# A change to a kernel

A Trainium2 kernel in raw Bass. Each change is traced through the code before it is run; then its result is given, and at the end why.

## The inputs

From the reference program:

~~~python
D_MODEL = 1024
BATCH = 1
SEQ = 256
DEPTH = 2
N_A = DEPTH // 2
N_B = DEPTH - N_A
H_A = 16
NOPE_A = 64
ROPE_A = 32
V_A = 64
Q_LORA = 768
KV_LORA = 256
WIDTH_A = H_A * V_A
QBLOCK = 128
H_B = 16
HD_B = 64
WIDTH_B = H_B * HD_B
MOBA_BLOCK = 256
MOBA_TOPK = 3
QCHUNK = 8
THETA = 10000.0
LN_EPS = 1e-5
RMS_EPS = 1e-6
ALPHA = (2 * DEPTH) ** 0.25
BETA = (8 * DEPTH) ** (-0.25)
DEPTH_2 = 1
EPS = 1e-6
GRID_W = 64
D_MIX = D_MODEL
GLA_HEADS = 4
GLA_DK = 64
GLA_DV = 128
GLA_KEY_WIDTH = GLA_HEADS * GLA_DK
GLA_WIDTH = GLA_HEADS * GLA_DV
GLA_GATE_RANK = 16
GLA_GATE_NORM = 16.0
GLA_CHUNK = 64
ATT_HEADS = 8
ATT_KV_HEADS = 2
ATT_HEAD_DIM = 64
ATT_WIDTH = ATT_HEADS * ATT_HEAD_DIM
ATT_KV_WIDTH = ATT_KV_HEADS * ATT_HEAD_DIM
Q_BLOCK = 128
ROPE_THETA = 10000.0
N_GROUPS = 8
EXPERTS_PER_GROUP = 8
N_EXPERTS = N_GROUPS * EXPERTS_PER_GROUP
TOP_K = 2
D_EXPERT = 512
MOE_BLOCK = 128
D_IN = 2336
_drawn_inputs = setup_inputs
def setup_inputs(seed=0):
    out = dict(first_inputs(seed))
    for name, value in second_inputs(seed + 1).items():
        if name != "x":
            out[name + "_2"] = value
    return out
def setup_inputs(seed=0):
    import zlib
    import numpy as np
    out = dict(_drawn_inputs(seed))
    spreads = {}
    factors = {'mla_q_norm': 8.0,
     'mla_kv_norm': 8.0,
     'gla_up_fwd_bias_2': 3.324,
     'gla_up_bwd_bias_2': 2.951,
     'gla_out_gain_2': 6.815,
     'q_norm_gain_2': 3.028,
     'k_norm_gain_2': 4.171,
     'att_out_gain_2': 3.177,
     'norm2_gain_2': 2.891,
     'b_group_2': 6.954,
     'b_expert_2': 8.0,
     'final_gain_2': 2.834}
    for name, (base, spread) in spreads.items():
        noise = np.random.default_rng([zlib.crc32(name.encode()), seed]).standard_normal(out[name].shape)
        drawn = base * np.exp(spread * noise) if base else spread * noise
        out[name] = __import__('jax').numpy.asarray(drawn.astype(out[name].dtype))
    for name, factor in factors.items():
        out[name] = (out[name] * factor).astype(out[name].dtype)
    return out
~~~

## The kernel

This version passes the check below. Parts that the changes do not touch are left out, as marked.

~~~python
from contextlib import ExitStack
import numpy as np
import concourse.bass as bass
from concourse import mybir
ALU = mybir.AluOpType
ACT = mybir.ActivationFunctionType
AX = mybir.AxisListType
F32 = mybir.dt.float32
F32R = mybir.dt.float32r
BF16 = mybir.dt.bfloat16
I32 = mybir.dt.int32
P = 128
D = 1024
SEQ = 256
TILES = SEQ // P
KD = D // P
# ... lines 17 to 20 left out
HD = 64
# ... lines 22 to 25 left out
RMS_EPS = 1e-6
GH, GDK, GDV = 4, 64, 128
GW = GH * GDK
CHUNK = 64
NCHUNK = SEQ // CHUNK
QH, KVH = 8, 2
NG, EPG = 8, 8
NE = NG * EPG
FE = 512
SLOTS = 32
GROUP = 4
# ... lines 37 to 39 left out
RING = 6
FRONT = 4
FRONT_SLOT = (4, 0, 2, 3)
SLOT = 4096
LAG = 2
BLOCKS = (
# ... lines 46 to 70 left out
def block_of(job):
    name, b, _ = job
    first = min(i for i, x in enumerate(BLOCKS) if x[0] == name)
# ... lines 74 to 87 left out
GATE_TURNED_AT = {7: 0, 11: 1, 15: 2}
KV_ORDER = [(way, step) for step in range(SEQ // 64 - 1) for way in range(2)]
RSQRT = {}
_at = 0
# ... lines 92 to 98 stand in the diff
GAIN_N1, GAIN_MIX, GAIN_N2, GAIN_ROWS = 0, 8, 16, 24
def shape_constants():
    f = np.float32
    tok = np.arange(SEQ, dtype=f)
# ... lines 103 to 118 left out
    src, dst = i[:, None], i[None, :]
# ... lines 120 to 138 left out
    at, out = 0, {}
# ... lines 140 to 143 left out
def build(nc, t):
    where, const_cols = const_layout()
    with ExitStack() as ctx:
        def sb(name, shape, dt=F32):
            return ctx.enter_context(nc.sbuf_tensor(name, shape, dt))
        def sem(name):
            return ctx.enter_context(nc.semaphore(name))
        bank = [ctx.enter_context(nc.psum_tensor(f"bank{i}", [P, 512], F32)) for i in range(8)]
# ... lines 152 to 164 left out
        ring = sb("ring", [P, RING, SLOT])
        ring_lo = shared("ring_lo", [P, RING, SLOT], ring_at)
        consts = sb("consts", [P, const_cols])
        res = sb("res", [P, TILES, D])
# ... lines 169 to 171 left out
        expert_area = nc.alloc_sbuf_tensor_at("expert_area", [P, KD * SEQ], F32, offset=xt_at)
        spare_at = aligned()
        spare = sb("spare", [P, 2, SLOT])
        def within_spare(name, shape, at, dt=F32):
# ... lines 176 to 187 left out
        wide = sb("wide", [P, TILES, D])
# ... lines 189 to 192 left out
        early_down = nc.alloc_sbuf_tensor_at("early_down", [P, SLOT], F32, offset=val_at)
# ... lines 194 to 206 left out
        small = sb("small", [P, 512])
# ... lines 208 to 211 left out
        rstd = sb("rstd", [P, RSQRT_COLS])
# ... lines 213 to 219 left out
        def const(name):
            a, n = where[name]
            return consts[:, a:a + n]
# ... lines 223 to 248 left out
        final_row = tmp[:, 1, :]
# ... lines 250 to 257 left out
        hidden_t = unused[:, 1024:1152]
# ... lines 259 to 261 left out
        top1, best1, top1_negative, top2, best2, ratio = (small[:, a:a + 2] for a in (168, 170, 172, 174, 176, 178))
        share, share1, share2 = (small[:, a:a + 2] for a in (180, 182, 184))
        logits = small[:, 0:2 * (NG + NE)].rearrange("p (t n) -> p t n", t=TILES)
        routing = tmp[:, 0, :].rearrange("p (t n) -> p t n", t=TILES)
        g_work, g_low = routing[:, :, 0:NG], routing[:, :, NG:2 * NG]
        work1, hot1, second, work2, chosen, part2 = (routing[:, :, a:a + NE] for a in (16, 80, 144, 208, 272, 336))
        q_scale = small[:, 192:194]
        logit_bank = bank[6:8]
        ranks_in = [bank[6][:, P:P + NE], bank[2][:, 0:NE]]
        counts_in = bank[3][:, 0:NE]
        routed = wide.rearrange("p t (c k) -> p t c k", c=KD)
        last_weighted = tmp[:, 0, 0:4 * P].rearrange("p (e t s) -> p e t s", e=2, t=TILES)
# ... lines 274 to 279 stand in the diff
        x_landed = [sem(f"x_landed{i}") for i in range(3)]
        warm_set = sem("warm_set")
        first_chunk_hi = sem("first_chunk_hi")
        first_chunk_split = sem("first_chunk_split")
# ... lines 284 to 291 left out
        row_landed = sem("row_landed")
# ... lines 293 to 354 left out
        first_gate_up_landed = [sem(f"first_gate_up_landed{i}") for i in range(GROUP)]
        first_down_landed = [sem(f"first_down_landed{i}") for i in range(GROUP)]
        first_part_used = sem("first_part_used")
        second_gate_up_landed = [sem(f"second_gate_up_landed{i}") for i in range(GROUP)]
        second_down_landed = [sem(f"second_down_landed{i}") for i in range(GROUP)]
# ... lines 360 to 368 left out
        hidden_ready = sem("hidden_ready")
        hidden_t_ready = sem("hidden_t_ready")
        down_in_psum = sem("down_in_psum")
# ... lines 372 to 377 stand in the diff
        final_begun = sem("final_begun")
        final_in_psum = sem("final_in_psum")
        final_squared = sem("final_squared")
        row_multiplied = sem("row_multiplied")
        out_ready_act = sem("out_ready_act")
        sum_in_psum = sem("sum_in_psum")
        res_kept = sem("res_kept")
        gates_ready = sem("gates_ready")
        act_chain = sem("act_chain")
        dve_chain = sem("dve_chain")
        out_ready = sem("out_ready")
        out_stored = sem("out_stored")
# ... lines 390 to 470 left out
        def _(sp):
            sp.dma_start(consts[:, 0:P], t["consts"][:, 0:P]).then_inc(ident_landed, 16)
            x_rows = t["x"].rearrange("b (t p) d -> p (b t) d", p=P)
            w_rows = t["mla_w_in"][0][:, 0:512].rearrange("(c p) n -> p c n", p=P)
            for i in range(4):
                if i < 3:
                    part = (slice(0, 256), slice(256, 512), slice(512, D))[i]
                    sp.dma_start(res[:, :, part], x_rows[:, :, part]).then_inc(x_landed[i], 16)
                sp.dma_start(quarter_of(i)[0].rearrange("p (c n) -> p c n", c=2),
                             w_rows[:, 2 * i:2 * i + 2, :]).then_inc(quarter_signal(i), 16)
            def load_small():
                for at, src in ((slice(0, Q_LORA), t["mla_q_norm"]), (slice(Q_LORA, D), t["mla_kv_norm"])):
                    sp.dma_start(latent_row[:, at], src.to_broadcast([P, src.shape[1]])).then_inc(latent_row_landed, 16)
                rows = ((GAIN_N1, t["norm1_gain_2"], 8),
# ... lines 485 to 490 left out
                for dst, src in ((router_b[:, 0:NG], t["b_group_2"]), (router_b[:, NG:], t["b_expert_2"]),
                                 (head_gain[:, 0:HD], t["q_norm_gain_2"]), (head_gain[:, HD:], t["k_norm_gain_2"])):
                    sp.dma_start(dst, src.to_broadcast([P, src.shape[1]])).then_inc(small_landed, 16)
                sp.dma_start(pick_gain[:], t["norm2_gain_2"][0].rearrange("(p c) -> p c", c=KD)).then_inc(
# ... lines 495 to 503 left out
            for b, (name, kc, first, n) in enumerate(BLOCKS):
# ... lines 505 to 510 left out
                dst = ring[:, slot_of(b), 0:kc * n].rearrange("p (c n) -> p c n", c=kc)
                sp.dma_start(dst, src).then_inc(block_landed[b % FRONT], 16)
                if b == 13:
                    load_router()
                if b == 2:
                    load_small()
                    sp.dma_start(consts[:, P:], t["consts"][:, P:]).then_inc(consts_landed, 16)
            def gate_or_up(name, e, dst, signal):
                src = t[name][0, bass.ds(e, 1)].rearrange("e (p c) f -> p (e c f)", c=KD)
                sp.dma_start(dst, src).then_inc(signal, 16)
            def down(e, dst, signal):
                src = t["w_down_2"][0, bass.ds(e, 1)].rearrange("e (p k) n -> p (e k n)", k=4)
                sp.dma_start(dst, src).then_inc(signal, 16)
# ... lines 524 to 533 left out
            def down_taken(count):
                return lambda: sp.wait_ge(down_in_psum, count)
            def load_further_experts(first, rounds, before=0):
                with sp.Fori(0, rounds) as r:
                    for i in range(GROUP):
                        taken = before + first + GROUP * r + (GROUP - 1 + i)
                        load_expert(GROUP * r + (first + GROUP + i), i % 2, hidden_taken(taken), down_taken(taken))
            def load_last_expert():
# ... lines 542 to 558 stand in the diff
                down(1, ring[:, 5, :], first_down_landed[1])
                projected("w_in_2", 4)
                gate_or_up("w_up_2", 0, ring[:, 1, :], first_gate_up_landed[0])
                down(0, ring[:, 2, :], first_down_landed[0])
                sp.wait_ge(decay_in_psum, 2)
                sp.wait_ge(gqa_ready, 2)
                gate_or_up("w_up_2", 3, spare[:, 1, :], first_gate_up_landed[3])
                sp.wait_ge(gla_intra, 2)
                down(2, early_down[:], first_down_landed[2])
                gate_or_up("w_up_2", 1, extra[:, 1, :], first_gate_up_landed[1])
# ... lines 569 to 588 left out
            for part in range(4):
# ... lines 590 to 594 left out
                for k, name in enumerate(("w_gate_2", "w_up_2")):
                    sp.dma_start(ring[:, k, at], t[name][0, 4].rearrange("(p c) f -> p (c f)", c=KD)[:, at]).then_inc(
# ... lines 597 to 617 left out
            for e in range(9, 3 * GROUP):
                load_expert(e, e % 2, hidden_taken(e - 1), down_taken(e - 1))
            load_further_experts(2 * GROUP, ROUNDS - 4)
            for i in range(GROUP - 1):
                e = NE - GROUP + i
                load_expert(e, i % 2, hidden_taken(e - 1), down_taken(e - 1))
            load_last_expert()
            sp.wait_ge(routing_ready, 1)
            most = sp.value_load(largest[0:1, 0:1], min_val=0, max_val=SEQ)
            with sp.If(most > SLOTS):
                with sp.Fori(1, PASSES) as p:
# ... lines 629 to 638 stand in the diff
            def scale_gla_heads(r, n):
                pool.wait_ge(rsqrt_done, n + 1)
                for tile in range(TILES):
                    o = wide[:, tile, 0:512]
# ... lines 643 to 656 left out
            def zero_other_heads():
                pool.wait_ge(proj_in_psum, JOB["moba_w_in", 0, 1] + 1)
                pairs = q_b.rearrange("p (c two) s -> p c two s", two=2)
                for odd in range(2):
                    rows = slice(HD * (1 - odd), HD * (2 - odd))
                    nc.gpsimd.memset(pairs[rows, :, odd, :], 0.0).then_inc(q_b_zeroed, 1)
# ... lines 663 to 673 left out
            for name, (n, a, w) in RSQRT.items():
# ... lines 675 to 679 left out
                nc.gpsimd.tensor_tensor(rstd[:, a:a + w], var[:, a:a + w], power[:, 0:w], ALU.pow).then_inc(
# ... lines 681 to 688 left out
        def _(act):
            def split_first(i):
                w, _, hi = quarter_of(i)
                act.wait_ge(quarter_signal(i), 16)
                if i == 0:
                    nc.scalar.copy(hi[:, 0:512], w[:, 0:512]).then_inc(first_chunk_hi, 1)
                    nc.scalar.copy(hi[:, 512:1024], w[:, 512:1024]).then_inc(hi_ready, 1)
                else:
                    nc.scalar.copy(hi, w).then_inc(hi_ready, 1)
            def split_second(i):
                w, _, hi = quarter_of(i, 1)
                act.wait_ge(second_quarter_signal(i), 16)
                nc.scalar.copy(hi, w).then_inc(hi_ready, 1)
            def turned_hi(i):
                act.wait_ge(tr_in_psum, i + 1)
                nc.scalar.copy(first_part(xt_hi, i), turned_part(i)).then_inc(x_hi_drained, 1)
# ... lines 705 to 712 left out
            def load_row(dst, src, signal):
                act.dma_start(dst, src.rearrange("(a n) -> a n", a=1).to_broadcast([P, src.shape[0]])).then_inc(
                    signal, 16)
# ... lines 716 to 721 left out
            def squares(src, column, spare=tmp[:, 0, :]):
                return nc.scalar.activation(spare[:, 0:src.shape[-1]], src, ACT.Square,
                                            accum_out=small[:, column:column + 1])
            chain = [0]
            def link(ins):
                chain[0] += 1
                ins.then_inc(act_chain, 1)
                act.wait_ge(act_chain, chain[0])
            def split_hi(b, piece, chunks=range(4)):
                k, w, _, hi = piece_of(b, piece)
# ... lines 732 to 930 left out
            def norm1(tile):
                n, a, _ = RSQRT[f"norm1t{tile}"]
                act.wait_ge(rsqrt_done, n + 1)
                return rstd[:, a:a + 1]
            def take_att(b, tile):
                r = norm1(tile)
                src = start_job(("w_in_2", b, tile))
                if b == 0:
                    nc.scalar.mul(z_in[:, tile, :], src[:, 0:32], r)
                    nc.scalar.mul(att_q[:, tile, 0:384], src[:, 32:416], r).then_inc(proj_in_sbuf, 1)
                else:
                    nc.scalar.mul(att_q[:, tile, 384:512], src[:, 0:128], r)
                    nc.scalar.mul(att_kv[:, tile, :], src[:, 128:384], r).then_inc(proj_in_sbuf, 1)
# ... lines 944 to 954 left out
            for tile in range(TILES):
# ... lines 956 to 959 left out
                nc.scalar.activation(log, log, ACT.Ln, bias=const("ones")[:, 0:1]).then_inc(decay_log, 1)
            for tile in range(TILES):
# ... lines 962 to 964 left out
                nc.scalar.mul(gla_qk[:, tile, GW:512], src[:, GW:512], norm1(tile)).then_inc(proj_in_sbuf, 1)
            for tile in range(TILES):
# ... lines 967 to 979 left out
                nc.scalar.mul(val[:, tile, 0:512], src[:], norm1(tile)).then_inc(proj_in_sbuf, 1)
# ... lines 981 to 987 left out
            for tile in range(TILES):
                act.wait_ge(gla_intra, tile + 1)
                o = wide[:, tile, 0:512].rearrange("p (a o e) -> p a o e", a=2, o=2)
                for odd in range(2):
                    src = gla_bank[tile][odd][:, 0:256].rearrange("p (a e) -> p a e", a=2)
                    nc.scalar.copy(o[:, :, odd, :], src).then_inc(gla_copied, 1)
            softmax_groups()
            act.wait_ge(gla_gated, 2)
            for tile in range(TILES):
                act.wait_ge(proj_in_sbuf, JOB["w_out_2", 1, tile] + 1)
                squares(res[:, tile, :], 186 + tile, unused).then_inc(sumsq_done, 1)
                n, a, _ = RSQRT[f"norm2t{tile}"]
                act.wait_ge(rsqrt_done, n + 1)
                nc.scalar.mul(routed[:, tile].rearrange("p c k -> p k c"),
                              res[:, tile, :].rearrange("p (k c) -> p k c", c=KD), rstd[:, a:a + 1]).then_inc(
# ... lines 1003 to 1009 left out
            def silu_gate(n, i):
                act.wait_ge(hidden_in_psum, GROUP * n + (i + 1))
                nc.scalar.activation(act_g, hidden_in[:, 0:P], ACT.Silu).then_inc(silu_done, 1)
            def drain_down(n, i):
                act.wait_ge(down_in_psum, GROUP * n + (i + 1))
                nc.scalar.copy(expert_out[SLOTS * i:SLOTS * i + SLOTS, 0:256], down_in[0:32, :])
                nc.scalar.copy(expert_out[SLOTS * i:SLOTS * i + SLOTS, 256:512],
                               down_in[32:64, :]).then_inc(down_drained_act, 1)
            def expert_rounds(rounds, base):
                with act.Fori(0, rounds) as r:
                    for i in range(GROUP):
                        silu_gate(base + r, i)
                        drain_down(base + r, i)
# ... lines 1023 to 1054 stand in the diff
            def link(ins):
                chain[0] += 1
                ins.then_inc(dve_chain, 1)
                dve.wait_ge(dve_chain, chain[0])
            def rsqrt(name):
                n, a, w = RSQRT[name]
                dve.wait_ge(rsqrt_done, n + 1)
                return rstd[:, a:a + w]
            def ask(name, ins):
                ins.then_inc(rsqrt_asked, 1)
            def variances(name):
                n, a, w = RSQRT[name]
                return var[:, a:a + w]
            tr = [0]
            def drain(dst, gain=None, rows=P, width=512):
# ... lines 1070 to 1075 left out
                else:
                    blocks = width // P
                    ins = nc.vector.tensor_tensor(dst, src, gain.rearrange("p (c a) -> p c a", a=1).to_broadcast(
# ... lines 1079 to 1148 left out
            for k in range(2):
                g = head_gain[:, HD * k:HD * k + HD]
                pairs = g.rearrange("p (d two) -> p d two", two=2)
                scale = HD ** -0.5 if k == 0 else 1.0
                for tile in range(TILES):
# ... lines 1154 to 1156 left out
                    for x in range(2):
                        dst = rope_g[:, 2 * k + 1, at].rearrange("p (d two) -> p d two", two=2)[:, :, x]
# ... lines 1159 to 1469 left out
                    link(rope_b(x, tile, heads, rope_g[:, k, at], rope_g[:, k + 1, at], "pairs", 0))
# ... lines 1471 to 1502 left out
            def mask_scores(tile):
# ... lines 1504 to 1506 left out
                for way in range(2):
                    mask = const("cum_fwd" if way == 0 else "cum_bwd")[:, P:2 * P].bitcast(I32)
                    for odd in range(2):
                        dst = (masked, masked_back)[way][:, tile, :].rearrange("p (a o s) -> p a o s", a=2, o=2)[:, :, odd, :]
# ... lines 1511 to 1565 left out
            def choose(tile):
# ... lines 1567 to 1570 left out
                nc.vector.scalar_tensor_tensor(logits[:, tile, :], logit_bank[tile][:, 0:NG + NE], r, router_b[:],
                                               ALU.mult, ALU.add).then_inc(logits_taken, 1)
# ... lines 1573 to 1592 left out
                nc.vector.scalar_tensor_tensor(chosen[:, tile, :], work2[:, tile, :], best2[:, at], hot1[:, tile, :],
                                               ALU.is_equal, ALU.add).then_inc(mask_ready, 1)
# ... lines 1595 to 1600 left out
            def onehot_of(r, tile):
                nc.vector.tensor_tensor(
                    onehot[:, tile, :].rearrange("p (e s) -> p e s", e=GROUP),
                    const("iota").rearrange("p (e s) -> p e s", e=1).to_broadcast([P, GROUP, SLOTS]),
                    rank[:, tile, bass.ds(GROUP * r, GROUP)].rearrange("p (e s) -> p e s", s=1).to_broadcast(
                        [P, GROUP, SLOTS]), ALU.is_equal).then_inc(onehot_ready, 1)
# ... lines 1607 to 1644 left out
            def hidden_of(x):
                dve.wait_ge(silu_done, x + 1)
                gate_up = [a.rearrange("p (q k) -> p k q", k=4) for a in (act_g, hidden_in[:, P:2 * P])]
                nc.vector.tensor_tensor(hidden.rearrange("p (k q) -> p k q", k=4), *gate_up, ALU.mult).then_inc(
                    hidden_ready, 1)
                dve.wait_ge(hidden_ready, x + 1)
                nc.vector.transpose(hidden_t, hidden).then_inc(hidden_t_ready, 1)
            def drain_down(n, i):
                dve.wait_ge(down_in_psum, GROUP * n + i + 1)
                nc.vector.tensor_copy(expert_out[SLOTS * i:SLOTS * i + SLOTS, 512:768], down_in[64:96, :])
                nc.vector.tensor_copy(expert_out[SLOTS * i:SLOTS * i + SLOTS, 768:1024],
                                      down_in[96:128, :]).then_inc(down_drained_dve, 1)
            def expert_round(r, n, following=True, taken=False):
# ... lines 1658 to 1660 left out
                if following:
                    dve.wait_ge(onehot_ready, 3 * n + 3)
                    onehots(r + 1)
                take_back(n)
# ... lines 1665 to 1670 stand in the diff
                for e in range(2):
                    slots = slice(P - SLOTS * (2 - e), P - SLOTS * (1 - e))
                    for tile in range(TILES):
                        last = nc.vector.tensor_copy(
                            last_weighted[:, e, tile, :].rearrange("p (j s) -> p j s", j=4),
                            weighted[:, tile, slots].rearrange("p (j s) -> p j s", j=1).to_broadcast([P, 4, SLOTS]))
# ... lines 1677 to 1679 left out
                for i in range(GROUP):
                    hidden_of(GROUP * n + i)
                    if i == 0:
                        dve.wait_ge(last_back_in_psum, 1)
# ... lines 1684 to 1692 stand in the diff
            nc.vector.tensor_copy(largest[:], small[:, 190:191]).then_inc(routing_ready, 1)
            dve.wait_ge(gates_exp, 2)
            link(nc.vector.scalar_tensor_tensor(share, ratio, 1.0, g_sum, ALU.add, ALU.mult))
            link(nc.vector.reciprocal(share1, share))
            link(nc.vector.tensor_tensor(share2, share1, ratio, ALU.mult))
# ... lines 1698 to 1701 left out
            link(last)
# ... lines 1703 to 1714 left out
            with dve.If(most > SLOTS):
                dve.wait_ge(final_in_psum, TILES)
                with dve.Fori(1, PASSES) as p:
                    dve.wait_ge(onehot_ready, 3 * ROUNDS * p)
                    nc.vector.tensor_scalar(rank[:], rank[:], -float(SLOTS), None, ALU.add).then_inc(rank_moved, 1)
                    dve.wait_ge(rank_moved, p)
                    onehots(0)
                    with dve.Fori(0, ROUNDS - 1) as r:
# ... lines 1723 to 1753 stand in the diff
            def transposes(blocks):
                n = tr[0]
                if n >= 2:
                    pe.wait_ge(tr_in_sbuf, n - 1)
                for i, x in enumerate(blocks):
                    rows, cols = x.shape[0], x.shape[-1]
                    last = nc.tensor.transpose(tr_bank[n % 2][0:cols, P * i:P * i + rows], x, ident[0:rows, 0:rows])
# ... lines 1761 to 1765 left out
            def project(job, between=()):
# ... lines 1767 to 1769 left out
                _, kc, _, width = BLOCKS[b]
# ... lines 1771 to 1782 left out
            def project_piece(job, piece, chunks=range(4)):
                n = JOB[job]
                tile, b = job[2], block_of(job)
                k, _, lo, hi = piece_of(b, piece)
                per = BLOCKS[b][1] // 2
                lo, hi = (a.rearrange("p (c n) -> p c n", c=per) for a in (lo, hi))
                dst = proj_bank[n % 2][:, 0:BLOCKS[b][3]]
# ... lines 1790 to 1804 left out
            def project_keys(part, tile):
                n = JOB["mla_w_ukv", part, tile]
                k, _, lo, hi = piece_of(block_of(("mla_w_ukv", 0, 0)), part // 2)
# ... lines 1808 to 1829 left out
            def attention_pairs(kind, scores, values, last_job, beside):
                def score(p):
                    h, tile = heads_of(p)
                    keys, dst = keys_of(tile), pair_bank(p)
# ... lines 1834 to 1838 left out
                    for j in range(2):
                        lhs, rhs = scores(h + j, tile, keys)
                        last = nc.tensor.matmul(dst[:, keys * j:keys * j + keys], lhs, rhs, start=(j == 0), stop=(j == 1),
                                                skip_group_check=True)
# ... lines 1843 to 2141 left out
            for tile in range(TILES):
                for h in range(GH):
                    pair, odd = h // 2, h % 2
                    rows = slice(GDK * odd, GDK * odd + GDK)
                    for j in range(2):
                        chunk = 2 * tile + j
                        ways = [(0, chunk - 1)] * (chunk > 0) + [(1, NCHUNK - 2 - chunk)] * (chunk < NCHUNK - 1)
                        for k, (way, step) in enumerate(ways):
                            nc.tensor.matmul(gla_bank[tile][odd][CHUNK * j:CHUNK * j + CHUNK, GDV * pair:GDV * pair + GDV],
# ... lines 2151 to 2153 left out
                                             skip_group_check=True)
            for tile in range(TILES):
                for h in range(GH):
                    pair, odd = h // 2, h % 2
                    last = nc.tensor.matmul(gla_bank[tile][odd][:, GDV * pair:GDV * pair + GDV], masked[:, tile, P * h:P * h + P],
                                            val[:, tile, GDV * h:GDV * h + GDV], start=False, stop=True,
                                            skip_group_check=True)
# ... lines 2161 to 2196 left out
            def pick_first(tile):
                pe.wait_ge(onehot_ready, tile + 1)
                pe.wait_ge(routed_ready, tile + 1)
                for c in range(KD):
                    last = nc.tensor.matmul(bank[c // 4][:, P * (c % 4):P * (c % 4) + P], routed[:, tile, c, :],
                                            onehot[:, tile, :], start=(tile == 0 and c % 4 == 0), stop=(tile == TILES - 1),
                                            skip_group_check=True)
# ... lines 2204 to 2212 left out
            nc.tensor.matmul(ranks_in[1], const("ones"), chosen[:, 0, :], start=True, stop=False, skip_group_check=True)
# ... lines 2214 to 2219 left out
            nc.tensor.matmul(ranks_in[1], const("tri"), chosen[:, 1, :], start=False, stop=True,
                             skip_group_check=True).then_inc(ranks_in_psum, 1)
            for tile in range(TILES):
                last = nc.tensor.matmul(counts_in, const("ones"), chosen[:, tile, :], start=(tile == 0),
                                        stop=(tile == 1))
# ... lines 2225 to 2252 left out
            def down(down_w, chunks):
                w = down_w if isinstance(down_w, list) else [down_w[:, D * k:D * k + D] for k in range(4)]
                for k in chunks:
                    for j in range(4):
                        last = nc.tensor.matmul(down_in[SLOTS * j:SLOTS * j + SLOTS, :],
                                                hidden_t[:, SLOTS * k:SLOTS * k + SLOTS],
                                                w[k][:, 256 * j:256 * j + 256], start=(k == 0), stop=(k == 3))
                if k == 3:
                    last.then_inc(down_in_psum, 1)
            def down_drained(x):
                pe.wait_ge(down_drained_act, x)
                pe.wait_ge(down_drained_dve, x)
# ... lines 2265 to 2276 left out
            def expert(n, i, fixed=None, unsignalled=0):
                x = GROUP * n + i
                gate_up, down_w = gate_up_of(fixed, i), down_of(fixed, i)
# ... lines 2280 to 2299 left out
                if i:
                    down_drained(x)
                down(down_w, range(4))
            def expert_round(n, fixed=None, unsignalled=0):
# ... lines 2304 to 2307 left out
                for i in range(GROUP):
                    expert(n, i, fixed, unsignalled)
                pe.wait_ge(back_ready, n + 1)
                down_drained(GROUP * n + GROUP)
                for k in range(4):
                    tile, half = k // 2, k % 2
# ... lines 2314 to 2319 stand in the diff
                pe.wait_ge(last_weighted_ready, 1)
                for e in range(2):
                    for tile in range(TILES):
# ... lines 2323 to 2328 stand in the diff
                rows = slice(0, SLOTS * 2)
                for tile in range(TILES):
                    for half in range(2):
                        at = slice(512 * half, 512 * half + 512)
# ... lines 2333 to 2364 stand in the diff
            most = pe.value_load(largest[0:1, 0:1], min_val=0, max_val=SEQ)
            with pe.Fori(2, ROUNDS - 1) as r:
# ... lines 2367 to 2372 stand in the diff
def kernel(**inputs):
    import concourse.bacc as bacc
    from concourse.bass_utils import run_bass_kernel_spmd as run
# ... lines 2376 to 2378 left out
    arrays["consts"] = np.concatenate(list(shape_constants().values()), axis=1)
# ... lines 2380 to 2384 left out
~~~

## The check

Each version is built for the chip and then run in the instruction-level simulator with its race detector on. The run must end, and the outputs must be finite and agree with the reference within bounds. A version can fail by a data race, a semaphore race, a deadlock, NaN or inf, wrong values, a read of memory that it has not written, or a refusal by the build. The simulator fills memory that was never written with NaN and refuses most reads of bytes that still belong to an earlier tile.

## Change 1, to the kernel above

~~~diff
--- before.py
+++ after.py
@@ -92,7 +92,7 @@
 for _n, (_name, _w) in enumerate((("mla", 4), ("ln0t0", 1), ("ln0t1", 1), ("ln1t0", 1), ("ln1t1", 1),
                                   ("norm1t0", 1), ("norm1t1", 1),
                                   ("qk", 20), ("gla", 8), ("att0", 1), ("att1", 1),
-                                  ("norm2t0", 1), ("norm2t1", 1), ("finalt0", 1), ("finalt1", 1))):
+                                  ("norm2t0", 1), ("norm2t1", 1), ("final", 2))):
     RSQRT[_name] = (_n, _at, _w)
     _at += _w
 RSQRT_COLS = _at
@@ -274,6 +274,10 @@
         last_back = tmp[:, 0, 4 * P:8 * P]
         last_out = [weighted.rearrange("p t s -> p (t s)"), onehot.rearrange("p t s -> p (t s)")]
         final_sum = [[bank[4], bank[5]], [bank[6], bank[7]]]
+        last_down_in = [bank[0][:, 0:P], bank[3][:, 2 * P:3 * P]]
+        gain_row = early_down[0:1, 0:D]
+        square_out = [early_down[:, D:D + 512], early_down[:, D + 512:2 * D]]
+        idle_bank = bank[1]
         hidden_in = bank[2][:, 0:2 * P]
         back_in, down_in = bank[3][:, 0:2 * P], bank[3][:, 2 * P:4 * P]
         late_down = [tmp[:, 1, :], res[:, 0, :], tmp[:, 0, :], res[:, 1, :]]
@@ -372,6 +376,11 @@
         down_drained_act = sem("down_drained_act")
         down_drained_dve = sem("down_drained_dve")
         last_landed = [sem(f"last_landed{i}") for i in range(4)]
+        last_half_in_psum = sem("last_half_in_psum")
+        last_half_act = sem("last_half_act")
+        last_half_dve = sem("last_half_dve")
+        row_in_psum = sem("row_in_psum")
+        row_ready = sem("row_ready")
         last_weighted_ready = sem("last_weighted_ready")
         last_back_in_psum = sem("last_back_in_psum")
         last_back_ready = sem("last_back_ready")
@@ -542,17 +551,17 @@
                 e = NE - 1
                 gate_up = ring[:, 3:5, :].rearrange("p m (c f) -> p m c f", c=KD)
                 hidden_taken(e - 1)()
-                src = t["w_gate_2"][0, e].rearrange("(p c) f -> p c f", c=KD)
-                sp.dma_start(gate_up[:, 0], src).then_inc(last_landed[0], 16)
-                src = t["w_up_2"][0, e].rearrange("(p c) f -> p c f", c=KD)
                 for half in range(2):
                     at = slice(4 * half, 4 * half + 4)
-                    sp.dma_start(gate_up[:, 1, at], src[:, at]).then_inc(last_landed[half], 16)
+                    for k, name in enumerate(("w_gate_2", "w_up_2")):
+                        src = t[name][0, e].rearrange("(p c) f -> p c f", c=KD)
+                        sp.dma_start(gate_up[:, k, at], src[:, at]).then_inc(last_landed[half], 16)
                 down_taken(e - 1)()
-                src = t["w_down_2"][0, e].rearrange("(p k) n -> p (k n)", k=4)
+                src = t["w_down_2"][0, e].rearrange("(p k) n -> p k n", k=4)
+                dst = ring[:, 2, :].rearrange("p (k n) -> p k n", k=4)
                 for half in range(2):
-                    at = slice(2048 * half, 2048 * half + 2048)
-                    sp.dma_start(ring[:, 2, at], src[:, at]).then_inc(last_landed[2 + half], 16)
+                    at = slice(512 * half, 512 * half + 512)
+                    sp.dma_start(dst[:, :, at], src[:, :, at]).then_inc(last_landed[2 + half], 16)
             def load_first_experts():
                 projected("w_in_2", 3)
                 gate_or_up("w_gate_2", 0, ring[:, 0, :], first_gate_up_landed[0])
@@ -629,10 +638,9 @@
                     for e in range(GROUP):
                         load_expert(e, e % 2, hidden_taken(NE * p + (e - 1)), down_taken(NE * p + (e - 1)))
                     load_further_experts(0, ROUNDS - 1, NE * p)
-            for n, (tile, at) in enumerate(((0, 0), (0, 512), (1, 512))):
-                half = slice(at, at + 512)
-                sp.wait_ge(out_ready, n + 1)
-                sp.dma_start(t["out"][0, tile * P:(tile + 1) * P, half], wide[:, tile, half]).then_inc(out_stored, 16)
+            for tile in range(TILES):
+                sp.wait_ge(out_ready, tile + 1)
+                sp.dma_start(t["out"][0, tile * P:(tile + 1) * P, 512:D], wide[:, tile, 512:D]).then_inc(out_stored, 16)
             sp.wait_ge(out_stored, 16 * 4)
         @block.gpsimd
         def _(pool):
@@ -1023,32 +1031,40 @@
             expert_rounds(ROUNDS - 1, 0)
             act.wait_ge(routing_ready, 1)
             most = act.value_load(largest[0:1, 0:1], min_val=0, max_val=SEQ)
-            load_row(final_row, t["final_gain_2"], row_landed)
+            act.dma_start(gain_row, t["final_gain_2"].rearrange("(a n) -> a n", a=1)).then_inc(row_landed, 16)
             for i in range(GROUP):
                 silu_gate(ROUNDS - 1, i)
                 if i < 2:
                     drain_down(ROUNDS - 1, i)
-                else:
+                elif i == 2:
                     act.wait_ge(down_in_psum, NE - GROUP + i + 1)
-                    nc.scalar.copy(last_out[i - 2][0:64, :], down_in[0:64, :]).then_inc(down_drained_act, 1)
+                    nc.scalar.copy(last_out[0][0:64, :], down_in[0:64, :]).then_inc(down_drained_act, 1)
+            def final_squares(tile, half):
+                return nc.scalar.activation(square_out[0], final_sum[tile][half][:], ACT.Square,
+                                            accum_out=small[:, 144 + 2 * half + tile:145 + 2 * half + tile])
+            act.wait_ge(last_half_in_psum, 1)
+            nc.scalar.copy(last_out[1][0:64, 0:P], last_down_in[0][0:64, :]).then_inc(last_half_act, 1)
+            act.wait_ge(final_in_psum, 1)
+            for tile in range(TILES):
+                last = final_squares(tile, 0)
+            last.then_inc(final_squared, 1)
+            act.wait_ge(down_in_psum, NE)
+            nc.scalar.copy(last_out[1][0:64, P:2 * P], last_down_in[1][0:64, :]).then_inc(down_drained_act, 1)
             with act.If(most > SLOTS):
                 with act.Fori(1, PASSES) as p:
                     expert_rounds(ROUNDS, ROUNDS * p)
                 act.wait_ge(sum_in_psum, ALL_SUMS)
-            for tile in range(TILES):
-                act.wait_ge(final_in_psum, tile + 1)
-                if tile:
-                    act.wait_ge(row_multiplied, 1)
-                for half in range(2):
-                    k = 2 * tile + half
-                    last = nc.scalar.activation(expert_area[:, 512 * k:512 * k + 512], final_sum[tile][half][:],
-                                                ACT.Square, accum_out=small[:, 144 + k:145 + k])
-                last.then_inc(final_squared, 1)
-            n, a, _ = RSQRT["finalt1"]
+                for tile in range(TILES):
+                    final_squares(tile, 0)
+            act.wait_ge(final_in_psum, 2)
+            final_squares(0, 1).then_inc(final_squared, 1)
+            n, a, _ = RSQRT["final"]
             act.wait_ge(rsqrt_done, n + 1)
-            nc.scalar.mul(wide[:, 1, 0:512], wide[:, 1, 0:512], rstd[:, a:a + 1]).then_inc(out_ready_act, 1)
-            act.wait_ge(out_ready_act, 1)
-            act.dma_start(t["out"][0, P:2 * P, 0:512], wide[:, 1, 0:512]).then_inc(out_stored, 16)
+            for tile in range(TILES):
+                nc.scalar.mul(wide[:, tile, 0:512], res[:, tile, 0:512], rstd[:, a + tile:a + tile + 1]).then_inc(
+                    out_ready_act, 1)
+                act.wait_ge(out_ready_act, tile + 1)
+                act.dma_start(t["out"][0, tile * P:(tile + 1) * P, 0:512], wide[:, tile, 0:512]).then_inc(out_stored, 16)
         @block.vector
         def _(dve):
             chain = [0]
@@ -1665,6 +1681,11 @@
                 for i in range(GROUP):
                     hidden_of(GROUP * n + i)
                     drain_down(n, i)
+            def first_half_multiplied():
+                for tile in range(TILES):
+                    last = nc.vector.tensor_tensor(res[:, tile, 0:512], final_sum[tile][0][:], final_row[:, 0:512],
+                                                   ALU.mult)
+                last.then_inc(row_multiplied, 1)
             def last_round(n):
                 weights(n, n)
                 dve.wait_ge(onehot_ready, 3 * n + 3)
@@ -1684,9 +1705,19 @@
                         nc.vector.tensor_copy(last_back, bank[0][:]).then_inc(last_back_ready, 1)
                     if i < 2:
                         drain_down(n, i)
-                    else:
+                        dve.wait_ge(row_in_psum, i + 1)
+                        nc.vector.tensor_copy(final_row[:, 512 * i:512 * i + 512], idle_bank[:]).then_inc(row_ready, 1)
+                    elif i == 2:
                         dve.wait_ge(down_in_psum, GROUP * n + i + 1)
-                        nc.vector.tensor_copy(last_out[i - 2][64:P, :], down_in[64:P, :]).then_inc(down_drained_dve, 1)
+                        nc.vector.tensor_copy(last_out[0][64:P, :], down_in[64:P, :]).then_inc(down_drained_dve, 1)
+                dve.wait_ge(last_half_in_psum, 1)
+                nc.vector.tensor_copy(last_out[1][64:P, 0:P], last_down_in[0][64:P, :]).then_inc(last_half_dve, 1)
+                dve.wait_ge(final_in_psum, 1)
+                dve.wait_ge(row_ready, 2)
+                first_half_multiplied()
+                dve.wait_ge(down_in_psum, NE)
+                nc.vector.tensor_copy(last_out[1][64:P, P:2 * P], last_down_in[1][64:P, :]).then_inc(
+                    down_drained_dve, 1)
             take_picked(0)
             dve.wait_ge(total_in_psum, 1)
             link(nc.vector.tensor_reduce(small[:, 190:191], counts_in, AX.X, ALU.max))
@@ -1723,31 +1754,18 @@
                         expert_round(r, ROUNDS * p + r)
                     expert_round(ROUNDS - 1, ROUNDS * p + (ROUNDS - 1), False)
                 dve.wait_ge(sum_in_psum, ALL_SUMS)
-            def ask_final(tile):
-                dve.wait_ge(final_squared, tile + 1)
-                a = 144 + 2 * tile
-                link(nc.vector.tensor_tensor(small[:, 148 + tile:149 + tile], small[:, a:a + 1], small[:, a + 1:a + 2],
-                                             ALU.add))
-                ask(f"finalt{tile}", nc.vector.tensor_scalar(variances(f"finalt{tile}"), small[:, 148 + tile:149 + tile],
-                                                             1 / D, RMS_EPS, ALU.mult, ALU.add))
-            dve.wait_ge(row_landed, 16)
+                first_half_multiplied()
             dve.wait_ge(final_in_psum, 2)
-            for half in range(2):
-                at = slice(512 * half, 512 * half + 512)
-                last = nc.vector.tensor_tensor(wide[:, 1, at], final_sum[1][half][:], final_row[:, at], ALU.mult)
-            last.then_inc(row_multiplied, 1)
-            def scaled_half(half, r):
-                at = slice(512 * half, 512 * half + 512)
-                nc.vector.scalar_tensor_tensor(wide[:, 0, at], final_sum[0][half][:], r, final_row[:, at],
-                                               ALU.mult, ALU.mult).then_inc(out_ready, 1)
-            ask_final(0)
-            r = rsqrt("finalt0")
-            scaled_half(0, r)
-            ask_final(1)
-            scaled_half(1, r)
-            r = rsqrt("finalt1")
-            dve.wait_ge(row_multiplied, 1)
-            nc.vector.tensor_scalar(wide[:, 1, 512:1024], wide[:, 1, 512:1024], r, None, ALU.mult).then_inc(out_ready, 1)
+            nc.vector.tensor_tensor_reduce(square_out[1], final_sum[1][1][:], final_sum[1][1][:], 1.0, 0.0, ALU.mult,
+                                           ALU.add, small[:, 147:148])
+            dve.wait_ge(final_squared, 2)
+            link(nc.vector.tensor_tensor(small[:, 148:150], small[:, 144:146], small[:, 146:148], ALU.add))
+            ask("final", nc.vector.tensor_scalar(variances("final"), small[:, 148:150], 1 / D, RMS_EPS, ALU.mult,
+                                                 ALU.add))
+            r = rsqrt("final")
+            for tile in range(TILES):
+                nc.vector.scalar_tensor_tensor(wide[:, tile, 512:D], final_sum[tile][1][:], r[:, tile:tile + 1],
+                                               final_row[:, 512:D], ALU.mult, ALU.mult).then_inc(out_ready, 1)
         @block.tensor
         def _(pe):
             tr = [0]
@@ -2314,6 +2332,13 @@
                     nc.tensor.matmul(final_sum[tile][half][:], back[:, P * tile:P * tile + P],
                                      expert_out[:, 512 * half:512 * half + 512], start=False, stop=False,
                                      skip_group_check=True).then_inc(sum_in_psum, 1)
+            def row_broadcast(half):
+                nc.tensor.matmul(idle_bank[:], const("ones")[0:1, :], gain_row[:, 512 * half:512 * half + 512],
+                                 start=True, stop=True).then_inc(row_in_psum, 1)
+            def stay_awake(n):
+                pairs = consts[:, 0:2 * P].bitcast(BF16)
+                for _ in range(n):
+                    nc.tensor.matmul(idle_bank[:], pairs[:, 0:P], pairs, start=True, stop=True)
             def last_round(n):
                 pick_tokens(n)
                 expert(n, 0)
@@ -2323,6 +2348,8 @@
                         k = TILES * e + tile
                         last = nc.tensor.transpose(bank[0][:, P * k:P * k + P], last_weighted[:, e, tile, :], ident)
                 last.then_inc(last_back_in_psum, 1)
+                pe.wait_ge(row_landed, 16)
+                row_broadcast(0)
                 expert(n, 1)
                 pe.wait_ge(back_ready, n + 1)
                 down_drained(GROUP * n + 2)
@@ -2333,32 +2360,61 @@
                         last = nc.tensor.matmul(final_sum[tile][half][:], back[rows, P * tile:P * tile + P],
                                                 expert_out[rows, at], start=False, stop=False, skip_group_check=True)
                 last.then_inc(final_begun, 1)
-                def packed_sums(e):
+                pe.wait_ge(row_ready, 1)
+                row_broadcast(1)
+                def packed_sums():
                     pe.wait_ge(last_back_ready, 1)
-                    down_drained(GROUP * n + e + 3)
+                    down_drained(GROUP * n + 3)
                     for turn in range(2):
-                        pe.wait_ge(final_begun, 2 * e + turn + 1)
+                        pe.wait_ge(final_begun, turn + 1)
                         for tile, j in ((0, turn), (0, 2 + turn), (1, 1 - turn), (1, 3 - turn)):
                             rows = slice(SLOTS * j, SLOTS * j + SLOTS)
                             last = nc.tensor.matmul(final_sum[tile][j // 2][:, 256 * (j % 2):256 * (j % 2) + 256],
-                                                    last_back[rows, P * (2 * e + tile):P * (2 * e + tile) + P],
-                                                    last_out[e][rows, :], start=False, stop=(e == 1 and turn == 1),
+                                                    last_back[rows, P * tile:P * tile + P],
+                                                    last_out[0][rows, :], start=False, stop=False,
                                                     skip_group_check=True)
-                            if e and turn and j >= 2:
-                                last.then_inc(final_in_psum, 1)
-                        if not (e and turn):
+                        last.then_inc(final_begun, 1)
+                def last_down(half):
+                    pe.wait_ge(last_landed[2 + half], 16)
+                    w = ring[:, 2, :].rearrange("p (k n) -> p k n", k=4)
+                    for k in range(4):
+                        for j in range(4):
+                            at = 512 * half + P * j
+                            last = nc.tensor.matmul(last_down_in[half][SLOTS * j:SLOTS * j + SLOTS, :],
+                                                    hidden_t[:, SLOTS * k:SLOTS * k + SLOTS], w[:, k, at:at + P],
+                                                    start=(k == 0), stop=(k == 3))
+                    last.then_inc((last_half_in_psum, down_in_psum)[half], 1)
+                def last_sums(half):
+                    if half == 0:
+                        pe.wait_ge(last_half_act, 1)
+                        pe.wait_ge(last_half_dve, 1)
+                    else:
+                        down_drained(GROUP * n + GROUP)
+                    for turn in range(4):
+                        pe.wait_ge(final_begun, 3 + 4 * half + turn)
+                        for tile in range(TILES):
+                            j = (turn + 2 * tile) % 4
+                            rows = slice(SLOTS * j, SLOTS * j + SLOTS)
+                            last = nc.tensor.matmul(final_sum[tile][half][:, P * j:P * j + P],
+                                                    last_back[rows, P * (2 + tile):P * (2 + tile) + P],
+                                                    last_out[1][rows, P * half:P * half + P], start=False,
+                                                    stop=(turn == 3), skip_group_check=True)
+                        if turn == 3:
+                            last.then_inc(final_in_psum, 1)
+                        if half == 0 or turn < 3:
                             last.then_inc(final_begun, 1)
                 expert(n, 2)
-                packed_sums(0)
+                packed_sums()
                 i, x = GROUP - 1, GROUP * n + GROUP - 1
                 for half in range(2):
-                    pe.wait_ge(last_landed[half], 16 * (2 - half))
+                    pe.wait_ge(last_landed[half], 32)
                     gate_and_up(i, ring[:, 3:5, :], range(4 * half, 4 * half + 4))
+                    if half == 0:
+                        stay_awake(10)
                 hidden_turned(x)
                 for half in range(2):
-                    pe.wait_ge(last_landed[2 + half], 16)
-                    down(ring[:, 2, :], (2 * half, 2 * half + 1))
-                packed_sums(1)
+                    last_down(half)
+                    last_sums(half)
             for n in range(2):
                 expert_round(n, fixed=n)
             pe.wait_ge(routing_ready, 1)
@@ -2367,6 +2423,8 @@
                 expert_round(r)
             last_round(ROUNDS - 1)
             with pe.If(most > SLOTS):
+                pe.wait_ge(final_squared, 1)
+                pe.wait_ge(row_multiplied, 1)
                 with pe.Fori(1, PASSES) as p:
                     with pe.Fori(0, ROUNDS) as r:
                         expert_round(ROUNDS * p + r, unsignalled=1)
~~~

### Trace

1. The diff hunk by hunk.
- RSQRT: `finalt0`, `finalt1` (one column each) become `final` (two columns).
- Names: `last_down_in` (bank 0 columns 0:128, bank 3 columns 256:384), `gain_row` and `square_out` in `early_down`, `idle_bank` = bank 1.
- Five semaphores: `last_half_in_psum`, `last_half_act`, `last_half_dve`, `row_in_psum`, `row_ready`.
- SP: expert 63's gate/up halves both go to `last_landed[half]`; its down weights are split by columns; SP stores two right halves.
- ACT: one-row gain DMA, half drains, squares of the left half, then scale and store of left halves.
- DVE: copies of the gain row, `first_half_multiplied`, half drains, `tensor_tensor_reduce`, one `final` request.
- PE: `row_broadcast`, `stay_awake`, `last_down`, `last_sums`, two waits in the `If`.

2. RSQRT. `final` takes one index and two columns, so the column total is unchanged. One `ask("final", ...)` matches one entry, and the pool's loop is over `RSQRT.items()`. Readers wait `n + 1`. This closes.

3. Loads. Each half issues gate and up, 16 each, so `last_landed[0]` and `[1]` reach 32; PE waits 32. `last_landed[2 + half]` reaches 16, and PE waits 16. The down view `p k n` with `at` = 0:512 or 512:1024 matches `w[:, k, at:at + P]`, whose last slice is 896:1024. Output stores: SP two, ACT two, total 64, equal to `16 * 4`.

4. Gain row. ACT's DMA writes `early_down[0:1, 0:1024]` in the last round, after the rounds before it. PE waits `row_landed` 16, then multiplies `const("ones")[0:1, :]` ([1,128]) by [1,512] into bank 1. DVE waits `row_in_psum` 1, copies, and sets `row_ready` 1; PE waits for that before `row_broadcast(1)`. Is there a cycle? PE's first broadcast stands after `expert(n, 0)` and the transposes, and DVE's wait stands after `last_back` is copied and expert 0 is drained. For the second, PE needs `down_drained` 4n+2, and DVE drains expert 1 before it waits `row_in_psum` 2. No cycle.

5. Can `stay_awake(10)` overwrite bank 1 before the second copy? PE has passed `down_drained(GROUP * n + 3)` in `packed_sums`. DVE's increment for i = 2 stands behind the copy for i = 1, and the Trainium skill (TensorE page) gives VectorE's queue as strict FIFO. The bank-1 copy is finished by then. The operand is `consts[:, 0:256]` as BF16, whose values are discarded.

6. `final_begun`: one from the two-expert sums. `packed_sums` waits 1, 2 and leaves 3. `last_sums(0)` waits 3, 4, 5, 6 and leaves 7. `last_sums(1)` waits 7, 8, 9, 10. In each turn the two matmuls use different tiles, hence different banks, and row tiles of different turns are separated by a wait. At half 0, turn 3, one matmul carries increments of both `final_in_psum` and `final_begun`; nothing printed settles whether the builder limits that. The values are right: half 0 gives `final_in_psum` 1 and half 1 gives 2.

7. Half drains. Bank 0 columns 0:128 are rewritten after `last_back_ready`; bank 3 after `down_drained(4n+3)`. ACT reads partitions 0:64 and DVE 64:128, so different quadrants. `down_in_psum` gets its NE-th increment from half 1; `down_drained_act` and `down_drained_dve` gain four each in the round. The layout of `last_out[1]` rows j, columns `P * half`, fits `final_sum[tile][half][:, P * j:...]`.

8. Left halves at `final_in_psum` 1. ACT runs `final_squares(0, 0)` and `(1, 0)`, reading banks 4 and 6 over 128 partitions. DVE runs `first_half_multiplied()`, reading `final_sum[0][0]` and `final_sum[1][0]`, the same banks, same partitions. Does a wait separate them? ACT's only gate is `final_in_psum` 1; DVE's are the same plus `row_ready` 2, met earlier. The removed code had `act.wait_ge(row_multiplied, 1)` before tile 1 and `final_squared` 1 before DVE's tile 0 reads. Neither remains here. The PSUM page counts ScalarE read against VectorE read on one bank and quadrant as `PSUM_COLLISION`, with wrong data. This is an unordered bank conflict.

9. Right half. ACT squares bank 5 and DVE reads bank 7, apart. `tensor_tensor_reduce` writes its sum to `small[:, 147:148]` with no `then_inc`. Next on DVE: `dve.wait_ge(final_squared, 2)`, then `link(... small[:, 144:146], small[:, 146:148], ALU.add)`, which reads column 147. Does a semaphore cover the DVE write? `final_squared` comes only from ACT: 1 after the left squares, 2 after `final_squares(0, 1)`. None tells of the reduce. The VectorE page says DRAIN does not make a same-engine read-after-write safe, and that a statistic may be read stale. Every comparable chain in the kernel goes through `link` or a self-wait such as `dve.wait_ge(hidden_ready, x + 1)`. This read races with the write on every schedule.

10. The same instruction takes both tensor inputs from PSUM. The PSUM page says that a VectorE instruction may take one, and that the second reads as zeros without an error. On that account tile 1's right square sum would be lost. Whether the builder refuses it is not shown; the page's measurement suggests that such an instruction can reach the chip.

11. The `If` path: PE waits `final_squared` 1 and `row_multiplied` 1, both given before the branch, so further sums do not overtake the first readers. ACT and DVE both reread banks 4 and 6 after `ALL_SUMS`, again unordered. Final reads of `res` by ACT follow `rsqrt_done`, behind DVE's multiplies.

12. Weighing. Two ordering faults are plain: ACT and DVE on banks 4 and 6 with nothing between them, and the unsignalled write of `small` column 147 read by the next DVE instruction. Both are certain from the printed waits. The two-PSUM operand could instead stop the build or give wrong values, and the double increment is a smaller doubt. The forecast is a data race or bank conflict, met in the final section.

Verdict before the run: it fails with a data race (chance of passing: 7 in 100).

### Result

The version was refused by the build.

~~~text
AssertionError: custom_op TENSOR_TENSOR_REDUCE: in0 and in1 are both PSUM; copy one to SBUF first
  line 2440, in kernel: build(nc, t)
  line 1068, in build: @block.vector
  line 1759, in _: nc.vector.tensor_tensor_reduce(square_out[1], final_sum[1][1][:], final_sum[1][1][:], 1.0, 0.0, ALU.mult,
~~~

## Trying a fix

Step 10 found this: in0 and in1 of TENSOR_TENSOR_REDUCE at line 1759 are both `final_sum[1][1][:]`, in PSUM. A repair must fill column 147 from one PSUM input. An ACT Square does, and its `final_squared` increment also covers step 9's unsignalled sum; a copy would need further waits.

~~~diff
--- before.py
+++ after.py
@@ -1041,5 +1041,5 @@
                     nc.scalar.copy(last_out[0][0:64, :], down_in[0:64, :]).then_inc(down_drained_act, 1)
             def final_squares(tile, half):
-                return nc.scalar.activation(square_out[0], final_sum[tile][half][:], ACT.Square,
+                return nc.scalar.activation(square_out[tile], final_sum[tile][half][:], ACT.Square,
                                             accum_out=small[:, 144 + 2 * half + tile:145 + 2 * half + tile])
             act.wait_ge(last_half_in_psum, 1)
@@ -1058,5 +1058,6 @@
                     final_squares(tile, 0)
             act.wait_ge(final_in_psum, 2)
-            final_squares(0, 1).then_inc(final_squared, 1)
+            final_squares(0, 1)
+            final_squares(1, 1).then_inc(final_squared, 1)
             n, a, _ = RSQRT["final"]
             act.wait_ge(rsqrt_done, n + 1)
@@ -1757,6 +1758,4 @@
                 first_half_multiplied()
             dve.wait_ge(final_in_psum, 2)
-            nc.vector.tensor_tensor_reduce(square_out[1], final_sum[1][1][:], final_sum[1][1][:], 1.0, 0.0, ALU.mult,
-                                           ALU.add, small[:, 147:148])
             dve.wait_ge(final_squared, 2)
             link(nc.vector.tensor_tensor(small[:, 148:150], small[:, 144:146], small[:, 146:148], ALU.add))
~~~

`final_squares(1, 1)` takes one input and writes column 144 + 2 + 1 = 147. The increment moves to this last square, so `final_squared` still ends at 2 and covers both right squares. Using both `square_out` areas keeps neighbouring squares apart. The remaining risks are step 8's unordered ACT and DVE reads of banks 4 and 6, the doubled increment of step 6, and anything else that the build refusal hid. Chance of passing: 54 in 100.

The patched version was refused by the build.

~~~text
AssertionError: I-6224: 2 semaphore updates (final_in_psum, final_begun) on one instruction; bass accepts 1. The compiler would reject final_begun. Put final_begun on a later instruction.
  line 1768, in build: @block.tensor
  line 2423, in _: last_round(ROUNDS - 1)
  line 2416, in last_round: last_sums(half)
  line 2404, in last_sums: last.then_inc(final_begun, 1)
~~~

### A second try, on top of the first

The TENSOR_TENSOR_REDUCE refusal is gone, and one that it hid now shows. I-6224 refuses two semaphore updates on one instruction, `final_in_psum` and `final_begun`, at line 2404. That is step 6's doubt: at half 0, turn 3, the change's two conditions both hold for one matmul. A repair needs one update there, with order kept. `final_in_psum` 1 can stand for the lost `final_begun`: half 0 then ends at 6 and half 1 starts by waiting for both, so its waits are 6, 7, 8, 9. Step 8's conflict is mended also. DVE multiplies the left halves after `final_squared` 1; in the `If`, PE waits for those first readers, and ACT must square again only after `row_multiplied` 2.

~~~diff
--- before.py
+++ after.py
@@ -1055,4 +1055,5 @@
                     expert_rounds(ROUNDS, ROUNDS * p)
                 act.wait_ge(sum_in_psum, ALL_SUMS)
+                act.wait_ge(row_multiplied, 2)
                 for tile in range(TILES):
                     final_squares(tile, 0)
@@ -1714,5 +1715,5 @@
                 dve.wait_ge(last_half_in_psum, 1)
                 nc.vector.tensor_copy(last_out[1][64:P, 0:P], last_down_in[0][64:P, :]).then_inc(last_half_dve, 1)
-                dve.wait_ge(final_in_psum, 1)
+                dve.wait_ge(final_squared, 1)
                 dve.wait_ge(row_ready, 2)
                 first_half_multiplied()
@@ -2390,6 +2391,7 @@
                     else:
                         down_drained(GROUP * n + GROUP)
+                        pe.wait_ge(final_in_psum, 1)
                     for turn in range(4):
-                        pe.wait_ge(final_begun, 3 + 4 * half + turn)
+                        pe.wait_ge(final_begun, 3 + 3 * half + turn)
                         for tile in range(TILES):
                             j = (turn + 2 * tile) % 4
@@ -2401,5 +2403,5 @@
                         if turn == 3:
                             last.then_inc(final_in_psum, 1)
-                        if half == 0 or turn < 3:
+                        else:
                             last.then_inc(final_begun, 1)
                 expert(n, 2)
~~~

Each turn now raises one semaphore. `final_begun` reaches 6 after half 0 and 9 after half 1's turn 2, matching every wait. ACT's first squares wait for nothing that DVE gives after `final_squared` 1, and in the `If` DVE raises `row_multiplied` to 2 without needing ACT's repeated squares, so no cycle arises. What remains is a hidden fault: reuse of `early_down`, the BF16 view in `stay_awake`, or bank 1. Chance of passing: 74 in 100.

The patched version passed the check.

The run confirms a version that builds and passes the check; it was not run on a chip. The patch cures both refusals for the check. It gives up DVE's share of the right-half squares, since ACT now makes all four. Holding DVE's left-half multiplies until `final_squared` 1 also forbids overlap on separate banks, such as ACT on bank 4 beside DVE on bank 6. No run tested that ordering alone, so it is not proven. Nothing printed shows whether the run entered the `If`, so the wait for `row_multiplied` 2 there rests on reading alone.

## Why change 1 failed

Two rules decide the case, one for each refused instruction, and each is broken on every schedule. The Trainium skill's PSUM page allows a VectorE instruction at most one tensor input from PSUM, and naming the same bank twice does not help, because the rule counts inputs. Before the change ACT made all four square sums, and each DVE operation on the final sums took one tensor from PSUM.

The second rule is the one in the second message: a compute instruction such as this matmul carries one semaphore update. The old `packed_sums` kept to it. Its last turn raised only `final_in_psum`, and `if not (e and turn)` kept `final_begun` off those matmuls. The change replaced that by `if half == 0 or turn < 3`, which no longer excludes the matmul that has already been given `final_in_psum`.

On a chip. The build refuses this version, so no program exists and nothing reaches a chip.

The trace in hindsight. Step 10 found the instruction and quoted the rule, then left open whether the builder refuses it. Step 12 put it below two ordering faults, and so the verdict named a data race instead of a refusal. The printed operand was illegal on every schedule, and a build check comes before any race; that was enough to rank this fault first.

Step 6 found the second refusal as well, as a matmul with two increments, and step 12 called it "a smaller doubt". The second run showed it to be enough to stop the build.

The ordering findings were not run by themselves. Step 9's missing wait on column 147 is sound by the VectorE page; the patched version removes that write from DVE. Step 8's conflict on banks 4 and 6 also stands on the printed lines; the patched version orders those reads through `final_squared` and `row_multiplied`. Step 9 claimed too much in saying that every comparable chain uses `link` or a self-wait, since many lines are left out. No step asked about the two left ACT squares that both write `square_out[0]` with no wait on the earlier write; the patched version alternates between two areas.

To carry over. When a change adds or alters a VectorE instruction with two tensor inputs, resolve each operand name to its allocation and count those in PSUM. Count the semaphore updates on each instruction too. The PSUM page's exceptions apart, more than one tensor input in PSUM, or more than one `then_inc` on an instruction, breaks a limit on every schedule, so rank it above any race that needs the program to run.
